# A change to a kernel

A Trainium2 kernel in raw Bass. Each change is traced through the code before it is run; then its result is given, and at the end why.

## The inputs

From the reference program:

~~~python
D_MODEL = 1024
BATCH = 1
SEQ = 256
DEPTH = 2
CTX_LEN = 256
GRID_W = 64
N_HEADS = 8
HEAD_DIM = 64
ATT_W = N_HEADS * HEAD_DIM
WIN_ROWS = 8
WIN_COLS = 16
HY_W = 512
HY_ORDER = 2
HY_SHORT = 3
HY_EMB = 33
HY_BANDS = (HY_EMB - 1) // 2
HY_FILT = 64
HY_DECAY_TARGET = 1e-2
HY_FAST_PCT = 0.3
HY_SLOW_PCT = 1.5
HY_MAX_DECAY = math.log(HY_DECAY_TARGET) / HY_FAST_PCT
HY_MIN_DECAY = math.log(HY_DECAY_TARGET) / HY_SLOW_PCT
HY_DECAY_SHIFT = 0.05
PROJ_W = 3 * ATT_W + 3 * HY_W + 2 * D_MODEL
D_FF = 2816
N_EXPERTS = 8
TOP_K = 2
N_DENSE = (DEPTH + 1) // 2
N_MOE = DEPTH // 2
N_MOD = 6
EPS = 1e-6
kernel_name = "hybrid_na_hyena_moe_dit_block"
_drawn_inputs = setup_inputs
def setup_inputs(seed: int = 0) -> dict:
    key = jax.random.key(seed)
    ks = jax.random.split(key, 32)
    f32 = jnp.float32
    def nrm(k, shape, s):
        return s * jax.random.normal(k, shape, f32)
    D = D_MODEL
    return {
        'x': nrm(ks[0], (BATCH, SEQ, D), 1.0),
        'c': nrm(ks[1], (BATCH, D), 1.0),
        'ctx': nrm(ks[2], (BATCH, CTX_LEN, D), 1.0),
        'c_ctx': nrm(ks[3], (D,), 1.0),
        'w_mod': nrm(ks[4], (DEPTH, D, N_MOD * D), 0.5 * D ** -0.5),
        'b_mod': nrm(ks[5], (DEPTH, N_MOD * D), 0.02),
        'norm1_g': 1.0 + nrm(ks[6], (DEPTH, D), 0.02),
        'norm2_g': 1.0 + nrm(ks[7], (DEPTH, D), 0.02),
        'w_in': nrm(ks[8], (DEPTH, D, PROJ_W), D ** -0.5),
        'rpb': nrm(ks[9], (DEPTH, N_HEADS, 2 * WIN_ROWS - 1, 2 * WIN_COLS - 1), 0.1),
        'hy_conv_w': nrm(ks[10], (DEPTH, HY_SHORT, 3 * HY_W), HY_SHORT ** -0.5),
        'hy_conv_b': nrm(ks[11], (DEPTH, 3 * HY_W), 0.02),
        'hy_w1': nrm(ks[12], (DEPTH, HY_EMB, HY_FILT), HY_EMB ** -0.5),
        'hy_b1': nrm(ks[13], (DEPTH, HY_FILT), 0.1),
        'hy_w2': nrm(ks[14], (DEPTH, HY_FILT, HY_FILT), HY_FILT ** -0.5),
        'hy_b2': nrm(ks[15], (DEPTH, HY_FILT), 0.1),
        'hy_w3': nrm(ks[16], (DEPTH, HY_FILT, HY_ORDER * HY_W), 0.05 * HY_FILT ** -0.5),
        'hy_freq': 1.0 + nrm(ks[17], (DEPTH, 2, HY_FILT), 0.02),
        'hy_bias': nrm(ks[18], (DEPTH, HY_ORDER, HY_W), 0.5),
        'w_pa': nrm(ks[19], (DEPTH, ATT_W, D), ATT_W ** -0.5),
        'w_pb': nrm(ks[20], (DEPTH, HY_W, D), HY_W ** -0.5),
        'w_o': nrm(ks[21], (DEPTH, D, D), D ** -0.5),
        'ffn_w1': nrm(ks[22], (N_DENSE, D, D_FF), D ** -0.5),
        'ffn_w3': nrm(ks[23], (N_DENSE, D, D_FF), D ** -0.5),
        'ffn_w2': nrm(ks[24], (N_DENSE, D_FF, D), D_FF ** -0.5),
        'moe_router': nrm(ks[25], (N_MOE, D, N_EXPERTS), D ** -0.5),
        'moe_w1': nrm(ks[26], (N_MOE, N_EXPERTS, D, D_FF), D ** -0.5),
        'moe_w3': nrm(ks[27], (N_MOE, N_EXPERTS, D, D_FF), D ** -0.5),
        'moe_w2': nrm(ks[28], (N_MOE, N_EXPERTS, D_FF, D), D_FF ** -0.5),
        'final_g': 1.0 + nrm(ks[29], (D,), 0.02),
    }
def setup_inputs(seed=0):
    import zlib
    import numpy as np
    out = dict(_drawn_inputs(seed))
    spreads = {}
    factors = {'norm1_g': 6.966,
     'norm2_g': 15.917,
     'rpb': 48.185,
     'hy_conv_b': 8.0,
     'hy_b1': 3.435,
     'hy_b2': 2.899,
     'hy_freq': 8.0,
     'final_g': 8.87}
    for name, (base, spread) in spreads.items():
        noise = np.random.default_rng([zlib.crc32(name.encode()), seed]).standard_normal(out[name].shape)
        drawn = base * np.exp(spread * noise) if base else spread * noise
        out[name] = __import__('jax').numpy.asarray(drawn.astype(out[name].dtype))
    for name, factor in factors.items():
        out[name] = (out[name] * factor).astype(out[name].dtype)
    return out
~~~

## The kernel

This version passes the check below. Parts that the changes do not touch are left out, as marked.

~~~python
import math
from contextlib import ExitStack
import numpy as np
import concourse.bass as bass
from concourse import mybir
F32 = mybir.dt.float32
R32 = mybir.dt.float32r
U32 = mybir.dt.uint32
ALU = mybir.AluOpType
ACT = mybir.ActivationFunctionType
AX = mybir.AxisListType.X
P = 128
D = 1024
DK = D // P
L = 256
TOK = 2 * L
# ... lines 17 to 19 left out
HEADS, HD = 8, 64
GRID, WIN = 64, 16
# ... lines 22 to 24 left out
NE = 8
BLK = 256
# ... lines 27 to 32 left out
NEG = -1e30
# ... lines 34 to 40 stand in the diff
SMALL_AT = {name: sum(c for _, c in SMALL[:i]) for i, (name, _) in enumerate(SMALL)}
N_SMALL = sum(c for _, c in SMALL)
POS_AT, FW1_AT, FW2_AT, FB_AT, N_MLP = 0, 256, 384, 448, 452
MOD_U, U_U, QKV_U, MERGE_U, WO_U, UP_U, DOWN_U = 24, 6, 6, 16, 4, 22, 16
MRING = 4
MCH = 48
MTRIPS = MOD_U // MRING
MODB, MTB = 4, 5
# ... lines 49 to 51 left out
SHIFT1, SCALE1, GATE1, SHIFT2, SCALE2, GATE2 = range(6)
# ... lines 53 to 57 left out
CAP, GRP = 96, 32
# ... lines 59 to 65 left out
SHORT = (1, 4, 7)
LONG_FROM = len(SHORT)
GATHERS = ((0, 1), (2, 3, 4), (5, 6, 7))
GATHER_STEPS = (4, 8, 8)
# ... lines 70 to 92 left out
def build(nc, t, out):
    base, n_units = unit_bases()
    top = ExitStack()
    with top:
        def sem(name):
            return top.enter_context(nc.semaphore(name))
# ... lines 99 to 107 left out
        X = sb(top, "x_residual", [P, DK, TOK])
# ... lines 109 to 114 left out
        ident = part_of("ident")
# ... lines 116 to 122 left out
        place_key, place_at, short_from = part_of("place_key"), part_of("place_at"), part_of("short_from")
        router = part_of("moe_router", "p (k e) -> p k e", k=DK)
        ones = sb(top, "ones", [P, P])
        eps = sb(top, "eps", [P, 1])
        unused = sb(top, "unused", [P, 1])
        svec = sb(top, "svec", [P, DK, P // MRING])
        mod = sb(top, "modulation", [P, 2 * MCH, 2])
        na1 = sb(top, "norm1_scale", [P, DK, 2])
        na2 = sb(top, "norm2_scale", [P, DK, 2])
        rs = sb(top, "rms", [P, TOK])
        mrow = rs[:, 0:BLK]
        sq = sb(top, "squares", [P, 2, TOK])
        act1 = sb(top, "filter_act", [P, L + 1])
        lone = sb(top, "lone_taps", [P, 8])
        PS = top.enter_context(nc.psum_tensor("psum", [P, 8, 512], F32))
        st = ExitStack()
        raw = sb(st, "raw_units", [P, 2, 2048])
        WH = sb(st, "units_hi", [P, 2, 2048], R32)
        WL = sb(st, "units_lo", [P, 2, 2048], R32)
        m1 = ExitStack()
        mring = sb(m1, "mod_units", [P, MRING, 2048])
# ... lines 144 to 148 left out
        HL = sb(st, "h_lo", [P, DK, TOK], R32)
# ... lines 150 to 167 left out
        def mod_rows(l, i):
            return mrow if l or 2 <= i < LATE_TRIP else mrow0[:]
# ... lines 170 to 193 left out
        bias = place("att_bias", 52, [P, HEADS, 6 * GRID])
        mask = place("att_mask", 64, [P, 6 * GRID])
        S = place("scores", 75, [P, 2, TOK])
# ... lines 197 to 203 left out
        MH = place("merged_hi", 51, [P, DK, TOK], R32)
        ML = place("merged_lo", 67, [P, DK, TOK], R32)
        part = place("hyena_part", 28, [P, DK, TOK])
# ... lines 207 to 214 left out
        def at(name, kb, shape, dt=F32):
            with ExitStack() as here:
                if kb:
                    sb(here, "gap_" + name, [P, int(kb * 256)])
                return sb(here, name, shape, dt)
        ering = [at(f"expert_units{n}", kb, [P, 2048]) for n, kb in enumerate(SLOTS_KB)]
        HTH = at("moe_h_tokens_hi", 32, [P, 2, D], R32)
        HTL = at("moe_h_tokens_lo", 40, [P, 2, D], R32)
        tri = at("before", 124, [P, P])
        iot = at("iota", 124.5, [P, ROUNDS * CAP])
        logits = at("logits", 126.5, [P, 2, NE])
# ... lines 226 to 230 left out
        msk = at("chosen", 127.0625, [P, 2, NE])
        wex = at("expert_weight", 127.125, [P, 2, NE])
        over = at("overflow", 127.1875, [P, NE])
        overi = at("overflow_flag", 127.25, [P, NE], mybir.dt.int32)
        rank = at("rank", 127.3125, [P, 2, NE])
# ... lines 236 to 242 stand in the diff
        gate_rows = at("gate2_rows", 141.5, [P, D])
        final_rows = at("final_rows", 145.5, [P, D])
# ... lines 245 to 253 left out
        key = at("place_keys", 162.0, [P, NE])
        place_of = at("places", 162.03125, [P, NE])
        order_f = at("expert_order_f", 162.0625, [P, NE])
        order_i = at("expert_order", 162.09375, [P, NE], mybir.dt.int32)
        rank_at = at("rank_by_place", 162.125, [P, 2, NE])
        late = at("rank_is_late", 162.1875, [P, 2, NE])
# ... lines 260 to 265 stand in the diff
        consts_in = sem("consts_in")
# ... lines 267 to 273 left out
        unit_done = sem("unit_done")
        evac = sem("evac")
# ... lines 276 to 282 left out
        md_pe = sem("md_pe")
        md_row, md_tr, md_out = sem("md_row"), sem("md_turn"), sem("md_out")
        setup_done = sem("setup_done")
        f_pe, f_po, f_ac, f_dv = (sem("f_" + s) for s in ("pe", "po", "ac", "dv"))
        n_sq, n_pe, n_rt = sem("n_sq"), sem("n_pe"), sem("n_rt")
        n_add = sem("n_add")
        n_t, n_hi, n_lo = sem("n_t"), sem("n_hi"), sem("n_lo")
# ... lines 290 to 302 left out
        o_ready = sem("o_ready")
# ... lines 304 to 309 stand in the diff
        p_sel = sem("p_sel")
        e_in = [sem(f"e_in{n}") for n in range(RING)]
        e_use, e_silu, e_mid, e_t = (sem("e_" + s) for s in ("use", "silu", "mid", "turned"))
        z_d, e_y = sem("z_down"), sem("e_out")
        y_gated, y_high, y_low, sc_pe, sc_ev = (sem("scatter_" + s) for s in ("gated", "hi", "lo", "pe", "ev"))
        x_pe, x_act, x_dve, gate_ready = (sem("x_" + s) for s in ("turned", "act", "dve", "gate_diag"))
        p_tr, p_selT = sem("p_tr"), sem("p_selT")
        rows_sent, row_ready, final_in = (sem("row_" + s) for s in ("sent", "index", "final"))
        row_in = [[sem(f"row_in{c_}{j_}") for j_ in range(2)] for c_ in range(2)]
        t_sq, t_sum, t_bias, t_root = (sem("t_" + s) for s in ("sq", "sum", "bias", "root"))
        g_pe, g_act, g_dve = (sem("g_" + s) for s in ("pe", "act", "dve"))
# ... lines 321 to 330 left out
        evb, n = [{}, {}], 0
# ... lines 332 to 337 left out
        att_steps = [[(qc, h) for qc in range(2 * l, 4) for h in range(HEADS)] for l in range(2)]
# ... lines 339 to 345 stand in the diff
            return sq[:, it % 2, 0:L] if q else scaled[:, k, s * L:(s + 1) * L]
# ... lines 347 to 366 left out
        def gather_steps_before(g, i):
            return sum(GATHER_STEPS) * g + sum(GATHER_STEPS[:i])
        def gather_out(i, j):
# ... lines 370 to 381 stand in the diff
            return PS[:, 0, :].rearrange("p (j t) -> p j t", j=2) if l else PS[:, 0:2, :]
# ... lines 383 to 397 left out
            def load(u, s, dst, src):
                sp.dma_start(dst, src).then_inc(raw_in[s], 16)
# ... lines 400 to 507 left out
        def _(pool):
            def load(dst, src, s):
                pool.dma_start(dst, src).then_inc(s, 16)
# ... lines 511 to 528 left out
            for l in range(2):
# ... lines 530 to 548 left out
                for k in range(1, pooled[2 * l + 1]):
                    square_add(2 * l + 1, k)
# ... lines 551 to 558 stand in the diff
                    pool.indirect_dma_start(to[:, c, :], None, expert_rows,
                                            bass.IndirectOffsetOnAxis(ap=row_i[:, 2 * c + j:2 * c + j + 1], axis=0)).then_inc(row_in[c][j], 16)
        @block.scalar
        def _(act):
            A = nc.scalar.activation
# ... lines 564 to 579 left out
            def norm_square(q, k):
                c0 = norm_c0[q]
                if 2 <= k < pooled[q] + 2:
                    act.wait_ge(n_add, adds_before[q] + max(1, k - 2))
                elif 8 * q + k >= 2:
                    act.wait_ge(n_pe, 8 * q + k - 1)
                slot = k % 2
                A(sq[:, slot, c0:TOK], X[:, k, c0:TOK], ACT.Square).then_inc(n_sq, 1)
            def root_table():
                A(unused[:], eps[:, 0:1], ACT.Sqrt)
            def norm_root(q):
                c0 = norm_c0[q]
                act.wait_ge(n_pe, 8 * q + 8)
                A(rs[:, c0:TOK], PS[:, 7, c0:TOK], ACT.Sqrt, bias=eps[:, 0:1], scale=1.0 / D).then_inc(n_rt, 1)
            def norm_hi(q, shift, hh, first=0, count=2 * DK):
                mb = MCH * (q // 2) + shift * DK
                todo = norm_items(q)
                for j in range(first, min(first + count, len(todo))):
                    k, s = todo[j]
                    it = items_before[q] + j
                    act.wait_ge(n_t, it + 1)
                    if q == 0:
                        act.wait_ge(md_out, 2)
                    dst = hh[:, k, 0:L] if q == 3 else hh[:, k, s * L:(s + 1) * L]
                    A(dst, norm_in(q, k, s, it), ACT.Identity,
                      bias=mod[:, mb + k, s:s + 1]).then_inc(n_hi, 1)
# ... lines 606 to 616 left out
            for l in range(2):
# ... lines 618 to 744 left out
                for i in range(4):
# ... lines 746 to 758 left out
                    A(MH[:, 2 * i:2 * i + 2, c0:TOK], sg[:, :, c0:TOK], ACT.Identity, scale=0.5).then_inc(m_hi, 1)
                act.wait_ge(n_lo, items_before[2 * l + 1])
                root_table()
# ... lines 762 to 772 stand in the diff
                    A(srows[:], srows[:], ACT.Silu).then_inc(rows_ready, 1)
# ... lines 774 to 783 left out
                    for m in range(DK):
                        for n in range(2):
                            u = b["down"] + 2 * m + n + 2
                            hi(u, n, u // 2, 11 * P if m < DK - 1 else 2048)
# ... lines 788 to 808 stand in the diff
                    if n:
                        act.wait_ge(e_mid, n)
                    A(sil[:, 0:rounds(g, e), 0:FF_W[r]], up_out(0, FF_W[r])[:, 0:rounds(g, e)], ACT.Silu).then_inc(e_silu, 1)
# ... lines 812 to 815 left out
                def high(e):
                    s, n = scatters_before(g, e), slots(g, e)
                    for i, (a, b) in enumerate(PIECES):
                        act.wait_ge(y_gated, 3 * s + i + 1)
# ... lines 820 to 830 stand in the diff
                        act.wait_ge(p_tr, 4 * g - 3 + q + 1 if g else 1)
                        if g:
                            A(selTs[0:CAP, 2 * q:2 * q + 2, :], PS[0:CAP, 6 + q % 2, :].rearrange("p (e t) -> p e t", e=2), ACT.Copy).then_inc(p_selT, 1)
                        else:
                            A(selT[0:CAP, 0, :], PS[0:CAP, 7, 0:L], ACT.Copy).then_inc(p_selT, 1)
                gathered(0)
# ... lines 837 to 850 stand in the diff
# ... lines 851 to 876 left out
        def _(dve):
# ... lines 878 to 907 left out
            def mod_row(l, i):
                dve.wait_ge(md_pe, MRING * trip(l, i) + MRING)
                V_.tensor_copy(mod_rows(l, i), mod_rows_out(l, i)).then_inc(md_row, 1)
            def mod_out(l, i):
                dve.wait_ge(md_tr, trip(l, i) + 1)
                m = bass.ds(MCH * l + 2 * MRING * CHUNK_AT[i], 2 * MRING)
                turned = mod_turn_out(l, i).rearrange("p (j n x) -> p n j x", j=2, n=MRING)[:, :, :, 0:2]
                TT(mod[:, m, :].rearrange("p (n j) s -> p n j s", j=2), turned,
                   bmod[:, m].rearrange("p (n j) -> p n j", j=2).unsqueeze(3).to_broadcast([P, MRING, 2, 2]),
                   ALU.add).then_inc(md_out, 1)
# ... lines 918 to 937 left out
            def norm_reciprocal(q):
                c0 = norm_c0[q]
                dve.wait_ge(n_rt, q + 1)
                link(V_.reciprocal(rs[:, c0:TOK], rs[:, c0:TOK]))
# ... lines 942 to 977 left out
            for l in range(2):
# ... lines 979 to 1166 left out
                for i in range(4):
# ... lines 1168 to 1177 left out
                    TT(sg[:, :, c0:TOK], sg[:, :, c0:TOK], part[:, 2 * i:2 * i + 2, c0:TOK], ALU.add).then_inc(m_sum, 1)
                    merge_lo(8 + 2 * i + 3)
                    dve.wait_ge(m_hi, 4 * l + i + 1)
                    STT(ML[:, 2 * i:2 * i + 2, c0:TOK], sg[:, :, c0:TOK], 0.5, MH[:, 2 * i:2 * i + 2, c0:TOK].bitcast(F32),
                        ALU.mult, ALU.subtract).then_inc(m_lo, 1)
                for n in range(WO_U):
                    dve.wait_ge(unit_done, b["wo"] + n + 1)
                    for j in range(2):
                        for s in range(l, 2):
                            m = 2 * n + j
                            cols = slice(s * L, (s + 1) * L)
                            last = STT(X[:, m, cols], PS[:, 2 * (n % 2) + j, cols], mod[:, MCH * l + GATE1 * DK + m, s:s + 1],
                                       X[:, m, cols], ALU.mult, ALU.add)
# ... lines 1191 to 1198 stand in the diff
                    mod_row(0, LATE_TRIP)
# ... lines 1200 to 1211 left out
                    for m in range(DK):
# ... lines 1213 to 1225 left out
                        if m == DK - 2:
# ... lines 1227 to 1244 stand in the diff
            for c in range(2):
                last = V_.max_index(ti[:, c, :], tv[:, c, :], logits[:, c, :])
# ... lines 1247 to 1252 left out
            TT(gt[:, :, 0:1], tv[:, :, 1:2], tv[:, :, 0:1], ALU.subtract).then_inc(r_top, 1)
            dve.wait_ge(r_mask, 1)
            link(TS(rank[:], msk[:], -1000.0, 1000.0, ALU.mult, ALU.add))
# ... lines 1256 to 1268 stand in the diff
            by_place(rank_at[:], rank[:])
            link(TT(late[:], rank_at[:], short_from.unsqueeze(1).to_broadcast([P, 2, NE]), ALU.is_ge))
# ... lines 1271 to 1301 left out
            def row_bias_of(n):
# ... lines 1303 to 1311 stand in the diff
            def experts(g):
# ... lines 1313 to 1319 stand in the diff
                    dve.wait_ge(e_use, done_at(g, e, "up3", r))
# ... lines 1321 to 1396 left out
                def added(e, h):
                    s = scatters_before(g, e)
                    for c in range(2):
# ... lines 1400 to 1402 left out
                        STT(XT[:, c, h * 512:(h + 1) * 512], PS[:, 2 * h + c, :], wex[:, c, e:e + 1], XT[:, c, h * 512:(h + 1) * 512],
                            ALU.mult, ALU.add).then_inc(sc_ev, 1)
                def rows_added():
                    for j, rows in enumerate((first_row, second_row)):
# ... lines 1407 to 1417 stand in the diff
                    dve.wait_ge(p_tr, 4 * g - 3)
                for i in range(NE // 2):
                    pair = [P, 2, 2, CAP]
                    TT(sel[:, :, 2 * i:2 * i + 2, :], iot[:, g * CAP:(g + 1) * CAP].unsqueeze(1).unsqueeze(1).to_broadcast(pair),
                       each_expert(rank_at[:, :, 2 * i:2 * i + 2], pair), ALU.is_equal).then_inc(p_sel, 1)
                    if i == 0:
                        if g == 0:
                            tokens_lo(1)
# ... lines 1426 to 1431 stand in the diff
                for e in range(NE):
                    if e:
                        turned(e - 1, 2)
# ... lines 1435 to 1444 stand in the diff
                    turned(e, 1)
# ... lines 1446 to 1467 left out
        def _(pe):
            MM, TR = nc.tensor.matmul, nc.tensor.transpose
            def mm3(o, wh, wl, xh, xl, first, last):
                MM(o, wh, xh, start=first, stop=False)
                MM(o, wh, xl, start=False, stop=False)
                return MM(o, wl, xh, start=False, stop=last)
            def ready(u):
                pe.wait_ge(lo_done, u + 1)
            def cols(s, k, j):
                a = k * BLK + j * P
                return slice(a, a + P)
            def features(s, banks, c0, xh, xl, ks=range(DK), wk=None):
                for j in range(2):
                    for n, k in enumerate(ks):
                        w = n if wk is None else wk + n
                        last = mm3(PS[:, banks + j, c0:TOK], WH[:, s, cols(s, w, j)], WL[:, s, cols(s, w, j)],
                                   xh[:, k, c0:TOK], xl[:, k, c0:TOK], n == 0, n == len(ks) - 1)
                return last
            def norm_sums(q, ks=range(DK)):
                c0 = norm_c0[q]
                for k in ks:
                    if k < pooled[q] - 1:
                        continue
                    if k == pooled[q] - 1:
                        pe.wait_ge(n_add, adds_before[q] + pooled[q] - 1)
                        MM(PS[:, 7, c0:TOK], ones[:], square_sum(q), start=True, stop=False).then_inc(n_pe, pooled[q])
# ... lines 1494 to 1504 stand in the diff
                        pe.wait_ge(m0_in[u], 16 * i)
                    else:
                        pe.wait_ge(m_in[u], 16)
                    for k in range(2 * u, 2 * u + 2):
                        for n in range(MRING):
                            a = k % 2 * D + n * BLK
                            last = MM(mod_rows_out(l, i)[n * rows:(n + 1) * rows], svec[:, k, :],
                                      mslot(l, i, u)[:, a:a + BLK], start=k == 0, stop=k == DK - 1)
                    last.then_inc(md_pe, 1)
            def mod_turn(l, i):
                pe.wait_ge(md_row, trip(l, i) + 1)
                if l or i:
                    pe.wait_ge(md_out, trip(l, i))
                for j in range(2):
                    last = TR(mod_turn_out(l, i)[:, j * P:(j + 1) * P], mod_rows(l, i)[:, j * P:(j + 1) * P], ident)
                last.then_inc(md_tr, 1)
# ... lines 1521 to 1604 left out
            for l in range(2):
# ... lines 1606 to 1783 left out
                for i in range(4):
# ... lines 1785 to 1800 left out
                        pe.wait_ge(g_part, 4 * l + 4)
# ... lines 1802 to 1807 stand in the diff
                    if n == 0:
                        for k in range(DK):
                            if k % 2 == 0:
                                pe.wait_ge(m_lo, 4 * l + 1 + k // 2)
                            for j in range(2):
# ... lines 1813 to 1823 stand in the diff
                    pe.wait_ge(evac, evb[0]["wo"] + WO_U)
                    streamed(1, 0).then_inc(unit_done, 1)
# ... lines 1826 to 1837 left out
                    for m in range(DK):
                        pe.wait_ge(evac, evb[l]["down"] + m - 1)
                        for s in range(2):
# ... lines 1841 to 1848 left out
                            last.then_inc(unit_done, 1)
                            if s == 0 and m:
                                norm_sums(2, [m - 1])
# ... lines 1852 to 1875 stand in the diff
                def gather(i):
                    first, n = GATHERS[i][0], len(GATHERS[i])
                    kp, before = DK // GATHER_STEPS[i], gather_steps_before(g, i)
                    for j in range(GATHER_STEPS[i]):
# ... lines 1880 to 1885 stand in the diff
                            pe.wait_ge((g_act, g_dve)[j], before // 2)
# ... lines 1887 to 1899 left out
                def up(e, kind, r):
# ... lines 1901 to 1908 left out
                    for u in range(4):
                        arrived(n + u)
                        W = ering[(n + u) % RING][:, 0:8 * w].rearrange("p (k c f) -> p k c f", k=2, c=4)
# ... lines 1912 to 1919 left out
                def down(e, r):
# ... lines 1921 to 1925 left out
                    for u in range(units_of("down", r)):
# ... lines 1927 to 1929 left out
                        W = ering[(n + u) % RING][:].rearrange("p (k c f) -> p k c f", k=2, c=4)
# ... lines 1931 to 1938 left out
                def last_down():
                    e, E = NE - 1, NE * g + NE - 1
                    n = unit_at(g, e, "down", 2)
                    for rr in range(rounds(g, e)):
                        for u in range(3):
# ... lines 1944 to 1947 left out
                            W = ering[(n + u) % RING][:].rearrange("p (k c f) -> p k c f", k=2, c=4)
# ... lines 1949 to 1958 left out
                def scatter(e):
# ... lines 1960 to 1963 left out
                    for h in range(2):
# ... lines 1965 to 1968 left out
                        for i, Y, ready in ((0, YH, y_high), (1, YL, y_low)):
                            pe.wait_ge(ready, 3 * s + (1, 3)[h])
                            for c in range(2):
                                ins = MM(PS[:, 2 * h + c, :], sel_turned(g, e)[0:rows, c * P:(c + 1) * P], Y[0:rows, h * 512:(h + 1) * 512],
# ... lines 1973 to 1990 stand in the diff
                        if g == 0:
                            pe.wait_ge(p_sel, NE // 2)
                            pe.wait_ge(x_dve, 3)
                            for c in range(2):
                                ins = TR(PS[0:CAP, 7, c * P:(c + 1) * P], sel[:, c, NE - 1, :].bitcast(F32), ident)
                        else:
                            pe.wait_ge(p_sel, NE // 2 * g + q + 1)
                            if q < 2:
                                pe.wait_ge((g_act, g_dve)[q], gather_steps_before(g, 1) // 2)
                            else:
                                pe.wait_ge(p_selT, 4 * g - 3 + q - 1)
                            for j in range(2):
                                for c in range(2):
# ... lines 2004 to 2026 stand in the diff
                    if e + 1 in GATHER_AT:
                        gather(GATHER_AT[e + 1])
# ... lines 2029 to 2040 left out
        self.eng, self.sem, self.n, self.i, self.per = eng, sem, 0, None, 0
# ... lines 2042 to 2046 left out
    def link(self, ins):
        ins.then_inc(self.sem, 1)
        self.n += 1
        self.eng.wait_ge(self.sem, self.n if self.i is None else self.n + self.per * self.i)
# ... lines 2051 to 2098 left out
        row, key = np.divmod(np.arange(6 * GRID), GRID)
# ... lines 2100 to 2153 left out
~~~

## The check

Each version is built for the chip and then run in the instruction-level simulator with its race detector on. The run must end, and the outputs must be finite and agree with the reference within bounds. A version can fail by a data race, a semaphore race, a deadlock, NaN or inf, wrong values, a read of memory that it has not written, or a refusal by the build. The simulator fills memory that was never written with NaN and refuses most reads of bytes that still belong to an earlier tile.

## Change 1, to the kernel above

~~~diff
--- before.py
+++ after.py
@@ -34,7 +34,7 @@
 MAGIC = 1.5 * 2.0 ** 23
 TWO_PI_PARTS = (6.28125, 0.0019350051879882812, 3.0199157663446036e-07)
 PI_CLIP = 3.1415925
-HTB = (1, 2, 3, 0)
+XTB = (4, 5, 0, 1)
 SMALL = (("cc", 2 * DK), ("ident", P), ("b_mod", 96), ("norm1_g", 2 * DK), ("norm2_g", 2 * DK),
          ("hy_conv_w", 72), ("hy_conv_b", 24), ("lone_decay", 8), ("row_base", NE), ("row_limit", NE),
          ("place_key", NE), ("place_at", NE), ("short_from", NE), ("moe_router", DK * 8))
@@ -236,7 +236,6 @@
         expert_rows = nc.dram_tensor("expert_rows", (rows_before(NE - 1), D), F32, kind="Internal").ap()
         mid = at("expert_mid", 127.5, [P, ROUNDS, BLK])
         midT = at("expert_midT", 130.5, [P, 8, CAP])
-        mo_h = at("moe_h", 133.5, [P, DK, L])
         selT = at("scatter", 30, [P, 1, L], R32)
         XT = at("x_tokens", 133.5, [P, 2, D])
         YO = at("expert_out", 104, [P, D])
@@ -260,6 +259,14 @@
         below = at("keys_below", 127.5, [P, NE, NE])
         at_place = at("expert_at_place", 127.75, [P, NE, NE])
         spread = at("by_place", 128.0, [P, 2, NE, NE])
+        router_n = at("router_scaled", 128.5, [P, DK, NE])
+        router_s = at("router_shifted", 128.75, [P, DK, NE])
+        tok_sums = at("token_square_parts", 129.0, [P, 2, 3])
+        tok_sum = at("token_square_sums", 129.0625, [P, 2])
+        tok_root = at("token_roots", 129.125, [P, 2])
+        tok_scale = at("token_scales", 129.1875, [P, 2])
+        logit_shift = at("logit_shift", 129.25, [P, NE])
+        shift_sum = at("router_shift_sum", 129.3125, [P, NE])
         sil = at("expert_silu", 149.5, [P, ROUNDS, BLK])
         G = at("gathered", 152.5, [P, DK, 3, CAP])
         sel = at("select", 24, [P, 2, NE, CAP], R32)
@@ -304,6 +311,8 @@
         r_pe, r_mask, r_rank, r_ev, h_tr, h_ev, h_lo = (sem("r_" + s) for s in
             ("pe", "mask", "rank", "ev", "htr", "hev", "hlo"))
         r_top = sem("r_top")
+        router_ready, shift_ready, tok_sq, tok_sum_ready, tok_root_ready, tok_ready = (sem("r_" + s) for s in
+            ("scaled", "shift", "sq", "sum", "root", "scale"))
         flag_ready = sem("flag_ready")
         order_ready = sem("order_ready")
         r_cnt = sem("r_cnt")
@@ -339,7 +348,7 @@
         def spectrum_bank(l, q):
             return (q + 2) % 8 if l else (0, 1, 2, 3, 6, 7)[q % 6]
         norm_c0 = [0, 0, 0, L, L, L]
-        pooled = [0, 6, 6, 6, 0, 0]
+        pooled = [0, 6, 6, 0, 0, 0]
         adds_before = [sum(c - 1 for c in pooled[:q] if c) for q in range(6)]
         items_before = [0, 16, 32, 48, 56]
         def norm_in(q, k, s, it):
@@ -370,12 +379,18 @@
             n, kp = len(GATHERS[i]), DK // GATHER_STEPS[i]
             return G[:, kp * j:kp * (j + 1), 0:n, :], \
                 PS[:, 6 + j % 2, 0:kp * n * CAP].rearrange("p (k e s) -> p k e s", k=kp, e=n)
+        def gather_evictions(i, j):
+            kp = DK // GATHER_STEPS[i]
+            to, of = gather_out(i, j)
+            for kk in range(kp):
+                k = kp * j + kk
+                yield to[:, kk], of[:, kk], na2[:, k, 1:2], mod[:, MCH + SHIFT2 * DK + k, 1:2]
         def trip(l, i):
             return MTRIPS if l else i
         def mod_rows_out(l, i):
-            return PS[:, 6 if (l, i) == (1, MTRIPS - 1) else MODB, 0:BLK]
+            return PS[:, 7 if (l, i) == (1, MTRIPS - 1) else MODB, 0:BLK]
         def mod_turn_out(l, i):
-            return PS[:, 6, BLK:2 * BLK] if (l, i) == (1, MTRIPS - 1) else PS[:, MTB, 0:BLK]
+            return PS[:, 3, 0:BLK] if (l, i) == (1, MTRIPS - 1) else PS[:, MTB, 0:BLK]
         def up_out(bank, w):
             return PS[:, bank:bank + 2, :].rearrange("p b (r f) -> p (b r) f", f=BLK)[:, 0:ROUNDS, 0:w]
         def att_gates(l):
@@ -551,8 +566,9 @@
             pool.wait_ge(unit_done, base[1]["wo"])
             load(tri[:], t["tri"], bias_in)
             load(iot[:], t["iota"], bias_in)
+            pool.wait_ge(g_pe, GATHER_STEPS[0])
+            load(final_rows[:], t["final_rows"], final_in)
             pool.wait_ge(row_ready, 1)
-            load(final_rows[:], t["final_rows"], final_in)
             pool.wait_ge(rows_sent, 16 * (NE - 1))
             for j, to in enumerate((first_row, second_row)):
                 for c in range(2):
@@ -762,11 +778,12 @@
                 for n in range(WO_U):
                     if l == 0 or n < 2:
                         hi(b["wo"] + n + 2, n % 2, b["wo"] // 2 + (n + 2) // 2)
-                    act.wait_ge(evac, evb[l]["wo"] + n + 1)
-                    for k in range(2 * n, 2 * n + 2):
-                        norm_square(2 * l + 1, k)
-                norm_root(2 * l + 1)
+                    if l == 0:
+                        act.wait_ge(evac, evb[l]["wo"] + n + 1)
+                        for k in range(2 * n, 2 * n + 2):
+                            norm_square(2 * l + 1, k)
                 if l == 0:
+                    norm_root(1)
                     norm_hi(1, SHIFT2, HH)
                     act.nop().then_inc(up_silu, 1)
                     act.wait_ge(rows_in, 16)
@@ -788,21 +805,34 @@
                         act.wait_ge(evac, evb[0]["down"] + m + 1)
                         norm_square(2, m)
                 else:
-                    act.wait_ge(unit_done, n_units)
-                    norm_hi(3, SHIFT2, mo_h)
+                    for part, pair, c, a, b_, to in ((0, 1, 0, 0, 512, 0), (0, 1, 1, 0, 512, 512), (1, 2, 0, 0, 256, 0), (1, 2, 1, 0, 256, 256), (2, 3, 0, 256, 512, 512), (2, 3, 1, 256, 512, 768)):
+                        act.wait_ge(h_tr, 2 * pair + c + 1)
+                        if part:
+                            act.wait_ge(tok_sq, part)
+                        A(sq[:, to // TOK, to % TOK:to % TOK + b_ - a], PS[:, XTB[2 * (pair // 2) + c], a:b_], ACT.Square,
+                          accum_out=tok_sums[:, c, part:part + 1]).then_inc(tok_sq, 1)
+                    act.wait_ge(tok_sum_ready, 1)
+                    A(tok_root[:], tok_sum[:], ACT.Sqrt, bias=eps[:, 0:1], scale=1.0 / D).then_inc(tok_root_ready, 1)
             def tokens_hi(hf):
                 for c in range(2):
-                    act.wait_ge(h_tr, 2 * hf + c + 1)
-                    A(HTH[:, c, hf * 512:(hf + 1) * 512], PS[:, HTB[2 * hf + c], :], ACT.Copy).then_inc(h_ev, 1)
+                    A(HTH[:, c, hf * 512:(hf + 1) * 512], PS[:, XTB[2 * hf + c], :], ACT.Identity,
+                      scale=tok_scale[:, c:c + 1]).then_inc(h_ev, 1)
+            act.wait_ge(tok_ready, 1)
             for hf in range(2):
                 tokens_hi(hf)
+            for c in range(2):
+                A(XT[:, c, 512:D], PS[:, XTB[2 + c], :], ACT.Copy).then_inc(x_act, 1)
+            act.wait_ge(md_pe, MRING * MTRIPS + MRING)
+            A(mod_rows(1, MTRIPS - 1), mod_rows_out(1, MTRIPS - 1), ACT.Copy).then_inc(md_row, 1)
             act.wait_ge(r_top, 1)
             A(gt[:, :, 1:2], gt[:, :, 0:1], ACT.Exp).then_inc(r_ev, 1)
             def experts(g):
                 def gathered(i):
                     for j in range(0, GATHER_STEPS[i], 2):
                         act.wait_ge(g_pe, gather_steps_before(g, i) + j + 1)
-                        A(*gather_out(i, j), ACT.Copy).then_inc(g_act, 1)
+                        for to, of, scale, shift in gather_evictions(i, j):
+                            last = A(to, of, ACT.Identity, bias=shift, scale=scale)
+                        last.then_inc(g_act, 1)
                 def silu(e, r):
                     n = ROUNDS * (NE * g + e) + r
                     act.wait_ge(e_use, done_at(g, e, "up1", r))
@@ -820,11 +850,8 @@
                         if s and i == 0:
                             act.wait_ge(sc_pe, 4 * s)
                         A(YH[0:n, a:b], YO[0:n, a:b], ACT.Copy).then_inc(y_high, 1)
-                def tokens_turned():
-                    for c in range(2):
-                        act.wait_ge(x_pe, 2 * c + 1)
-                        A(XT[:, c, 0:4 * P], PS[:, 6, :], ACT.Copy).then_inc(x_act, 1)
-                    act.wait_ge(x_pe, 5)
+                def gates_spread():
+                    act.wait_ge(x_pe, 1)
                     A(gate_rows[:, 0:4 * P], PS[:, 6, :], ACT.Copy).then_inc(x_act, 1)
                 def select_turned():
                     for q in range(4 if g else 1):
@@ -837,14 +864,17 @@
                 for e in range(NE):
                     silu(e, 0)
                     if e == 0:
-                        if g == 0:
-                            tokens_turned()
-                        select_turned()
+                        if g:
+                            select_turned()
                     elif g:
                         high(e - 1)
                     else:
+                        if e == 1:
+                            gates_spread()
                         rows_out(e - 1)
                     silu(e, 1)
+                    if g == 0 and e == 1:
+                        select_turned()
                     silu(e, 2)
                     if e + 1 in GATHER_AT:
                         gathered(GATHER_AT[e + 1])
@@ -1191,8 +1221,16 @@
                     last.then_inc(evac, 1)
                     if l == 0 or n < 2:
                         lo(b["wo"] + n + 2, n % 2)
-                norm_reciprocal(2 * l + 1)
+                    if l and n == 0:
+                        shift2 = mod[:, MCH + SHIFT2 * DK:MCH + (SHIFT2 + 1) * DK, 1]
+                        TT(router_n[:], router, na2[:, :, 1].unsqueeze(2).to_broadcast([P, DK, NE]), ALU.mult).then_inc(router_ready, 1)
+                        link(TT(router_s[:], router, shift2.unsqueeze(2).to_broadcast([P, DK, NE]), ALU.mult))
+                        V_.tensor_reduce(shift_sum[:], router_s[:].rearrange("p k e -> p e k"), AX, ALU.add).then_inc(router_ready, 1)
+                    if l and n == 2:
+                        dve.wait_ge(shift_ready, 1)
+                        V_.tensor_copy(logit_shift[:], PS[:, 7, 0:NE])
                 if l == 0:
+                    norm_reciprocal(1)
                     norm_lo(1, SHIFT2, na2, HH, HL)
                     for credit in (up_mid, up_lo):
                         dve.nop().then_inc(credit, 1)
@@ -1227,18 +1265,25 @@
                             rows_biased(SHIFT1, GATE1, 0, BOTH_ROWS)
                     dve.wait_ge(md_rows, 2)
                 else:
-                    norm_lo(3, SHIFT2, na2, None, None)
-                    mod_row(1, MTRIPS - 1)
+                    dve.wait_ge(tok_sq, 6)
+                    V_.tensor_reduce(tok_sum[:], tok_sums[:], AX, ALU.add).then_inc(tok_sum_ready, 1)
+                    dve.wait_ge(tok_root_ready, 1)
+                    V_.reciprocal(tok_scale[:], tok_root[:]).then_inc(tok_ready, 1)
+                    dve.wait_ge(tok_ready, 1)
             def tokens_lo(hf):
                 for c in range(2):
                     dve.wait_ge(h_ev, 2 * hf + c + 1)
-                    TT(HTL[:, c, hf * 512:(hf + 1) * 512], PS[:, HTB[2 * hf + c], :],
-                       HTH[:, c, hf * 512:(hf + 1) * 512].bitcast(F32), ALU.subtract).then_inc(h_lo, 1)
+                    if hf:
+                        dve.wait_ge(x_act, c + 1)
+                    STT(HTL[:, c, hf * 512:(hf + 1) * 512], PS[:, XTB[2 * hf + c], :], tok_scale[:, c:c + 1],
+                        HTH[:, c, hf * 512:(hf + 1) * 512].bitcast(F32), ALU.mult, ALU.subtract).then_inc(h_lo, 1)
             def each_expert(ap, shape):
                 return ap.unsqueeze(3).to_broadcast(shape)
             dve.wait_ge(bias_in, 16 * 6)
             dve.wait_ge(r_pe, 1)
-            link(V_.tensor_copy(logits[:], PS[:, 4:6, 0:NE]))
+            for c in range(2):
+                last = STT(logits[:, c, :], PS[:, 6, c * NE:(c + 1) * NE], tok_scale[:, c:c + 1], logit_shift[:], ALU.mult, ALU.add)
+            link(last)
             for c in range(2):
                 last = V_.max(tv[:, c, :], logits[:, c, :])
             link(last)
@@ -1256,13 +1301,12 @@
             square, twice = [P, NE, NE], [P, 2, NE, NE]
             tokens_lo(0)
             dve.wait_ge(r_cnt, 1)
-            link(STT(key[:], PS[:, 4, 0:NE], float(NE), place_key, ALU.mult, ALU.add))
+            link(STT(key[:], PS[:, 2, 0:NE], float(NE), place_key, ALU.mult, ALU.add))
             link(TT(below[:], key[:].unsqueeze(1).to_broadcast(square), key[:].unsqueeze(2).to_broadcast(square), ALU.is_lt))
             link(V_.tensor_reduce(place_of[:], below[:], AX, ALU.add))
             link(TT(at_place[:], place_of[:].unsqueeze(1).to_broadcast(square), place_at.unsqueeze(2).to_broadcast(square), ALU.is_equal))
-            mod_out(1, MTRIPS - 1)
             dve.wait_ge(r_rank, 1)
-            link(TT(rank[:], rank[:], PS[:, 5, 0:2 * NE].rearrange("p (c e) -> p c e", c=2), ALU.add))
+            link(TT(rank[:], rank[:], PS[:, 3, 0:2 * NE].rearrange("p (c e) -> p c e", c=2), ALU.add))
             def by_place(dst, src):
                 link(TT(spread[:], src.unsqueeze(2).to_broadcast(twice), at_place[:].unsqueeze(1).to_broadcast(twice), ALU.mult))
                 link(V_.tensor_reduce(dst, spread[:], AX, ALU.add))
@@ -1303,9 +1347,9 @@
                 dve.wait_ge(t_sq, n)
                 TS(row_bias[:], row_sum[:, 0, :], 1.0 / D, EPS, ALU.mult, ALU.add).then_inc(t_bias, 1)
             def overflow():
-                dve.wait_ge(r_cnt, 1)
-                link(TS(over[:], place_of[:], LONG_FROM - 0.5, float(GRP), ALU.is_lt, ALU.mult))
-                link(TT(over[:], over[:], PS[:, 4, 0:NE], ALU.add))
+                link(TS(order_f[:], place_of[:], LONG_FROM - 0.5, float(GRP), ALU.is_lt, ALU.mult))
+                link(TT(over[:], key[:], place_key, ALU.subtract))
+                link(STT(over[:], over[:], 1.0 / NE, order_f[:], ALU.mult, ALU.add))
                 link(V_.tensor_reduce(over[:, 0:1], over[:], AX, ALU.max))
                 TS(overi[:, 0:1], over[:, 0:1], CAP + 0.5, None, ALU.is_gt).then_inc(flag_ready, 1)
                 dve.wait_ge(flag_ready, 1)
@@ -1313,7 +1357,9 @@
                 def gathered(i):
                     for j in range(1, GATHER_STEPS[i], 2):
                         dve.wait_ge(g_pe, gather_steps_before(g, i) + j + 1)
-                        V_.tensor_copy(*gather_out(i, j)).then_inc(g_dve, 1)
+                        for to, of, scale, shift in gather_evictions(i, j):
+                            last = TS(to, of, scale, shift, ALU.mult, ALU.add)
+                        last.then_inc(g_dve, 1)
                 def product(e, r):
                     n = ROUNDS * (NE * g + e) + r
                     dve.wait_ge(e_silu, n + 1)
@@ -1407,11 +1453,11 @@
                         for c in range(2):
                             dve.wait_ge(row_in[c][j], 16)
                             link(STT(XT[:, c, :], rows[:, c, :], row_w[:, c, j:j + 1], XT[:, c, :], ALU.mult, ALU.add))
-                def tokens_turned():
+                def first_halves():
                     for c in range(2):
-                        dve.wait_ge(x_pe, 2 * c + 2)
-                        V_.tensor_copy(XT[:, c, 4 * P:D], PS[:, 7, :]).then_inc(x_dve, 1)
-                    dve.wait_ge(x_pe, 6)
+                        V_.tensor_copy(XT[:, c, 0:4 * P], PS[:, XTB[c], :]).then_inc(x_dve, 1)
+                def gates_spread():
+                    dve.wait_ge(x_pe, 2)
                     V_.tensor_copy(gate_rows[:, 4 * P:D], PS[:, 7, :]).then_inc(x_dve, 1)
                 if g:
                     dve.wait_ge(e_use, N_EXPERT_UNITS * g)
@@ -1426,6 +1472,7 @@
                             expert_order()
                         gathered(0)
                         if g == 0:
+                            mod_out(1, MTRIPS - 1)
                             gate_weights()
                             overflow()
                             gate_spread()
@@ -1435,10 +1482,12 @@
                     product(e, 0)
                     if e == 0:
                         if g == 0:
-                            tokens_turned()
+                            first_halves()
                     elif g:
                         parted(e - 1)
                     else:
+                        if e == 1:
+                            gates_spread()
                         gated(e - 1)
                     turned(e, 0)
                     product(e, 1)
@@ -1494,11 +1543,11 @@
                         continue
                     pe.wait_ge(n_sq, 8 * q + k + 1)
                     MM(PS[:, 7, c0:TOK], ones[:], sq[:, k % 2, c0:TOK], start=k == 0, stop=k == DK - 1).then_inc(n_pe, 1)
-            def mod_units(l, i):
+            def mod_units(l, i, first=0, end=MRING):
                 if l or i:
                     pe.wait_ge(md_row, trip(l, i))
                 rows = P // MRING
-                for u in range(MRING):
+                for u in range(first, end):
                     if l:
                         pe.wait_ge(m2_in[u], 16)
                     elif i:
@@ -1802,6 +1851,20 @@
                     if i >= 2:
                         pe.wait_ge(m_sum, 4 * l + i - 1)
                     features(1, bank + 2, c0, OAH, OAL, range(4)).then_inc(unit_done, 1)
+                def tokens_turn(pair):
+                    pe.wait_ge(evac, evb[1]["wo"] + pair + 1)
+                    if pair == WO_U - 1:
+                        pe.wait_ge(tok_sq, 4)
+                    for c in range(2):
+                        for m in (2 * pair, 2 * pair + 1):
+                            last = TR(PS[:, XTB[2 * (m // 4) + c], m % 4 * P:(m % 4 + 1) * P], X[:, m, L + c * P:L + (c + 1) * P], ident)
+                        last.then_inc(h_tr, 1)
+                    for m in (2 * pair, 2 * pair + 1):
+                        for c in range(2):
+                            last = MM(PS[:, 6, c * NE:(c + 1) * NE], X[:, m, L + c * P:L + (c + 1) * P], router_n[:, m, :],
+                                      start=m == 0 and c == 0, stop=m == DK - 1, skip_group_check=True)
+                    if pair == WO_U - 1:
+                        last.then_inc(r_pe, 1)
                 for n in range(WO_U):
                     ready(b["wo"] + n)
                     pe.wait_ge(evac, evb[l]["wo"] + n - 1)
@@ -1813,11 +1876,23 @@
                                 last = mm3(PS[:, j, c0:TOK], WH[:, 0, cols(0, k, j)], WL[:, 0, cols(0, k, j)],
                                            MH[:, k, c0:TOK], ML[:, k, c0:TOK], k == 0, k == DK - 1)
                     else:
-                        last = features(n % 2, 2 * (n % 2), c0, MH, ML)
+                        for j in range(2):
+                            if l and j:
+                                if n == 1:
+                                    pe.wait_ge(router_ready, 2)
+                                    MM(PS[:, 7, 0:NE], ones[:], shift_sum[:], start=True, stop=True).then_inc(shift_ready, 1)
+                                tokens_turn(n - 1)
+                            for k in range(DK):
+                                last = mm3(PS[:, 2 * (n % 2) + j, c0:TOK], WH[:, n % 2, cols(n % 2, k, j)], WL[:, n % 2, cols(n % 2, k, j)],
+                                           MH[:, k, c0:TOK], ML[:, k, c0:TOK], k == 0, k == DK - 1)
                     last.then_inc(unit_done, 1)
-                    if n:
-                        norm_sums(2 * l + 1, (2 * n - 2, 2 * n - 1))
-                norm_sums(2 * l + 1, (DK - 2, DK - 1))
+                    if n and l == 0:
+                        norm_sums(1, (2 * n - 2, 2 * n - 1))
+                if l:
+                    mod_units(1, MTRIPS - 1, 0, 1)
+                    tokens_turn(WO_U - 1)
+                else:
+                    norm_sums(1, (DK - 2, DK - 1))
                 if l == 0:
                     mod_units(0, LATE_TRIP)
                     ready(b["up"])
@@ -1852,24 +1927,13 @@
                         if m == DK - 2:
                             pe.wait_ge(md_use, BOTH_ROWS)
                             filter_taps(1)
-            mod_units(1, MTRIPS - 1)
-            pe.wait_ge(n_rt, 4)
-            for k in range(DK):
-                pe.wait_ge(n_hi, items_before[3] + k + 1)
-                for c in range(2):
-                    last = MM(PS[:, 4 + c, 0:NE], mo_h[:, k, c * P:(c + 1) * P], router[:, k, :], start=k == 0, stop=k == DK - 1)
-                if k == DK - 1:
-                    last.then_inc(r_pe, 1)
-                for c in range(2):
-                    turned = TR(PS[:, HTB[2 * (k // 4) + c], k % 4 * P:(k % 4 + 1) * P], mo_h[:, k, c * P:(c + 1) * P], ident)
-                    if k % 4 == 3:
-                        turned.then_inc(h_tr, 1)
-            mod_turn(1, MTRIPS - 1)
+            mod_units(1, MTRIPS - 1, 1, 3)
             pe.wait_ge(r_mask, 1)
-            MM(PS[:, 4, 0:NE], ones[:], msk[:, 0, :], start=True, stop=False)
-            MM(PS[:, 4, 0:NE], ones[:], msk[:, 1, :], start=False, stop=True).then_inc(r_cnt, 1)
-            MM(PS[:, 5, 0:2 * NE], tri[:], msk[:].rearrange("p c e -> p (c e)"), start=True, stop=True)
-            MM(PS[:, 5, NE:2 * NE], ones[:], msk[:, 0, :], start=False, stop=True, skip_group_check=True).then_inc(r_rank, 1)
+            MM(PS[:, 2, 0:NE], ones[:], msk[:, 0, :], start=True, stop=False)
+            MM(PS[:, 2, 0:NE], ones[:], msk[:, 1, :], start=False, stop=True).then_inc(r_cnt, 1)
+            MM(PS[:, 3, 0:2 * NE], tri[:], msk[:].rearrange("p c e -> p (c e)"), start=True, stop=True)
+            MM(PS[:, 3, NE:2 * NE], ones[:], msk[:, 0, :], start=False, stop=True, skip_group_check=True).then_inc(r_rank, 1)
+            mod_units(1, MTRIPS - 1, 3, 4)
             pe.wait_ge(h_ev, 2)
             pe.wait_ge(h_lo, 2)
             def experts(g):
@@ -1880,6 +1944,8 @@
                         if i == 0 and g == 0 and j == 2:
                             pe.wait_ge(h_ev, 4)
                             pe.wait_ge(h_lo, 4)
+                        if g == 0 and i == 0 and j == 1:
+                            pe.wait_ge(md_row, MTRIPS + 1)
                         if j >= 2:
                             pe.wait_ge((g_act, g_dve)[j % 2], (before + j) // 2)
                         elif before:
@@ -1973,18 +2039,11 @@
                                          start=i == 0, stop=i == 1)
                                 if i:
                                     ins.then_inc(sc_pe, 1)
-                def tokens_turn():
-                    for q in range(4):
-                        pe.wait_ge((g_act, g_dve)[q % 2], gather_steps_before(g, 1) // 2)
-                        if q >= 2:
-                            pe.wait_ge((x_act, x_dve)[q % 2], q // 2)
-                        for kk in range(4):
-                            c = L + q // 2 * P
-                            ins = TR(PS[:, 6 + q % 2, kk * P:(kk + 1) * P], X[:, q % 2 * 4 + kk, c:c + P], ident)
-                        ins.then_inc(x_pe, 1)
+                def gates_spread():
+                    pe.wait_ge(g_act, gather_steps_before(g, 1) // 2)
+                    pe.wait_ge(g_dve, gather_steps_before(g, 1) // 2)
                     pe.wait_ge(gate_ready, 1)
                     for h in range(2):
-                        pe.wait_ge((x_act, x_dve)[h], 2)
                         MM(PS[:, 6 + h, :], ones[:], gate_diag[:, 4 * h:4 * h + 4, :].rearrange("p k f -> p (k f)"), start=True, stop=True).then_inc(x_pe, 1)
                 def select_turn():
                     for q in range(4 if g else 1):
@@ -2004,23 +2063,28 @@
                                     ins = TR(PS[0:CAP, 6 + q % 2, j * L + c * P:j * L + (c + 1) * P], sel[:, c, 2 * q + j, :].bitcast(F32), ident)
                         ins.then_inc(p_tr, 1)
                 pe.wait_ge(p_sel, NE // 2 * g + 1)
+                gather(0)
                 if g == 0:
-                    pe.wait_ge(md_out, MTRIPS + 1)
-                gather(0)
+                    mod_turn(1, MTRIPS - 1)
+                    pe.wait_ge(x_act, 2)
                 for e in range(NE):
                     up(e, "up1", 0)
+                    if g == 0 and e == 0:
+                        pe.wait_ge(md_out, MTRIPS + 1)
                     up(e, "up3", 0)
+                    if g == 0 and e == 1:
+                        gates_spread()
                     if e:
                         down(e - 1, 2)
                         if g:
                             scatter(e - 1)
                             pe.wait_ge(sc_ev, 4 * scatters_before(g, e))
-                    else:
-                        if g == 0:
-                            tokens_turn()
+                    elif g:
                         select_turn()
                     up(e, "up1", 1)
                     up(e, "up3", 1)
+                    if g == 0 and e == 1:
+                        select_turn()
                     down(e, 0)
                     up(e, "up1", 2)
                     up(e, "up3", 2)
~~~

### Trace

**1. Hunks in diff order.**
- `HTB` becomes `XTB = (4, 5, 0, 1)`, a bank table.
- `mo_h` is removed (133.5 KiB, where `XT` also lies).
- `router_n` to `shift_sum` are new, at 128.5 to 129.34 KiB.
- Six new semaphores: `router_ready` to `tok_ready`.
- `pooled[3]` goes from 6 to 0.
- `gather_evictions` is new. Last mod trip: rows move from bank 6 to bank 7, turn output from bank 6 to bank 3.
- Pool: `final_rows` loads after `g_pe >= 4`, not after `row_ready`.
- ACT: norm 3 is removed; token squares, scaled `HTH`, the `XT` second halves and the last mod row copy are added.
- DVE: `router_n`, `shift_sum`, `logit_shift` inside the WO loop; token scale; logits from bank 6; counts from banks 2 and 3; `overflow` from `key`; `mod_out` after `gathered(0)`.
- PE: `tokens_turn` inside WO; mod units split 0, 1-2, 3; the gate spread and, for g = 0, the select turn move to e = 1.

**2. New small tiles.** `spread` is 2·8·8·4 = 512 bytes from 128.0, ending at 128.5. `router_n` is 256 bytes, to 128.75; `router_s` runs to 129.0. `tok_sums` is 24 bytes against a 64-byte gap; `logit_shift` and `shift_sum` are 32 bytes each, the first ending before 129.3125. Of the `at` tiles they share bytes only with `mid` (127.5 to 130.5), which is written later, in the experts. What occupied 128.5 KiB during WO rests on left-out `place` lines.

**3. Norm 3 removal.** Do its counts survive? `norm_root` runs for q = 0, 1, 2, and q = 2 waits `n_rt >= 3`, which those supply. The pool loop for l = 1 becomes `range(1, 0)`, empty. The printed PE wait `n_rt, 4` is removed too. `n_lo` for l = 1 waits 48, untouched. The counts agree.

**4. Token turns and squares.** `tokens_turn(pair)` puts pairs 0, 1 in banks 4, 5 and pairs 2, 3 in banks 0, 1. Pair 2 runs at n = 3, j = 1, after `evac >= wo+3`, so the n = 2 reads of banks 0, 1 are over. Pair 3 writes columns 256-511 of banks ACT reads for part 1; `pe.wait_ge(tok_sq, 4)` covers both part-0 and both part-1 squares. The `sq` targets: part 1 reuses slot 0 after `tok_sq >= 1`, part 2 reuses slot 1 after `tok_sq >= 2`. The three parts sum 512 + 256 + 256 features. This holds.

**5. Logits.** Bank 6 takes 16 columns, `start` only at m = 0, c = 0. The Trainium skill's PSUM page states that a start clears the written bits of the whole bank over the quadrants written, so c = 1 finds clear bits and overwrites, and later m accumulate. The value is scale·Σx·na2·router + Σshift·router, the same algebra as before. `shift_sum` is reduced over k, then summed over partitions by `ones`.

**6. Bank 7 in layer 1, users in order.** PE, at n = 1, j = 1:
`MM(PS[:, 7, 0:NE], ones[:], shift_sum[:], ...).then_inc(shift_ready, 1)`.
It waits `router_ready >= 2`, and both increments come on DVE after the n = 0 evacuation. No cycle: PE needs only n = 0 evacuated.
DVE, at n = 2: `dve.wait_ge(shift_ready, 1)` then `V_.tensor_copy(logit_shift[:], PS[:, 7, 0:NE])`.
PE, after the loop: `mod_units(1, MTRIPS - 1, 0, 1)`, which writes `mod_rows_out(1, 5)`, now `PS[:, 7, 0:256]`, in four 32-partition strips with `start=k == 0`.

**7. Is the DVE read of bank 7 ordered before that PE write?** At n = 2 DVE runs the STTs, then `last.then_inc(evac, 1)`, making `evac` wo+3, and only after that the `tensor_copy`. The copy carries no increment.
PE at n = 3: `ready(wo+3)` concerns `lo`, done in DVE's n = 1 trip. `evac >= wo+2` is n = 1. At j = 1, `tokens_turn(2)` waits `evac >= wo+3`, the increment issued before the copy. Then 24 matmuls, `unit_done`, and `mod_units`.
`mod_units` waits `md_row >= trip(1,5) = 6`, satisfied by layer 0's trips, and `m2_in[0] >= 16`, a DMA completion.
The first signal that implies the copy is done is the n = 3 `evac`, wo+4. PE waits for that in `tokens_turn(3)`, called one line after `mod_units(..., 0, 1)`. The order is missing.

**8. Could something else supply it?** Only the load behind `m2_in[0]` remains, and its issuing lines are left out. It would need to wait for `evac >= wo+4` or something later; nothing printed suggests this, and splitting off unit 0 ahead of `tokens_turn(3)` reads as work meant to fill the wait for that very evacuation. Program order on PE does not hold back DVE. The overlap is in the same bytes, columns 0-7, and the same bank in all four quadrants; the PSUM page calls PE write against VectorE read there a collision. A late copy would also take mod partials as `logit_shift`.

**9. The rest of the mod trip.** `md_pe` reaches 24 + 1 + 2 + 1 = 28; ACT waits 4·6+4 = 28. ACT's `md_row` increment makes 7, after six DVE increments that PE had waited for, so no semaphore ambiguity. Gather step j = 1 waits `md_row >= 7` before reusing bank 7. `mod_turn` into bank 3 follows `gather(0)`, which waits `p_sel`, issued after DVE's rank read of bank 3. `mod_out` makes `md_out` 7 before `up3`. ACT blocks on `md_pe` 28 until PE passes `r_mask`, which DVE raises without ACT's exp; no cycle appears.

**10. Banks 0, 1, 4, 5 at expert start.** PE waits `h_lo >= 4` at gather step 2 and `x_act >= 2` before `up1`, closing banks 0 and 1. `first_halves` reads banks 4 and 5 after `product(0, 0)`; which bank `down` uses is left out, so that place stays undecided. `select_turn` waits `x_dve >= 3` (two halves plus one gate copy), which matches.

**11. `final_rows`.** The load now follows `g_pe >= 4`, hence all WO matmuls on PE. The addresses of `gate_diag` are left out, so nothing is claimed there.

**12. Weighing.** The unordered pair on bank 7, DVE's `logit_shift` copy against PE's first mod unit, is met at the end of layer 1's WO loop, before any expert work. On the printed lines no wait closes it. Counts, algebra and other bank reuses hold. The forecast is a data race, with residual doubt over the hidden `m2_in[0]` load.

Verdict before the run: it fails with a data race (chance of passing: 24 in 100).

### Result

The version failed with a data race.

~~~text
PsumBankConflict: PSUM bank conflict (core 0): PE WRITE(psum) and the earlier DVE READ(psum) both use PSUM bank 7, partitions 0-31, and nothing orders them: the earlier instruction is DVE instruction #735 and engine PE is only synchronized with DVE instructions through #734.
Prior Instruction I-7129 : DVE TensorCopy wait:S[r_shift]>=1 out=[dt.float32@logit_shift_set:[[8, 128], [1, 8]]] in=[dt.float32@psum_set+3584:[[4096, 128], [1, 8]]] 
Current Instruction I-13177 :  PE Matmult wait:S[m2_in0]>=16 out=[dt.float32@psum_set+3584:[[4096, 32], [1, 256]]] in=[dt.float32@expert_units7_set:[[2048, 128], [1, 256]], dt.float32@svec_set:[[256, 128], [1, 32]]] start_tensor_calc=True stop_tensor_calc=False tile_size=(128, 32) tile_position=(0, 0) 
~~~

## Trying a fix

Step 7 found this fault: DVE #735 is the `logit_shift` copy of bank 7, I-13177 the first matmul of `mod_units(1, MTRIPS - 1, 0, 1)`. PE's wait for `evac` wo+3 covers #734 only, so the copy must precede that increment.

~~~diff
--- before.py
+++ after.py
@@ -1227,5 +1227,5 @@
                         link(TT(router_s[:], router, shift2.unsqueeze(2).to_broadcast([P, DK, NE]), ALU.mult))
                         V_.tensor_reduce(shift_sum[:], router_s[:].rearrange("p k e -> p e k"), AX, ALU.add).then_inc(router_ready, 1)
-                    if l and n == 2:
+                    if l and n == 1:
                         dve.wait_ge(shift_ready, 1)
                         V_.tensor_copy(logit_shift[:], PS[:, 7, 0:NE])
~~~

With the copy in trip n = 1, DVE issues it before trip 2's STTs and `evac` wo+3, which PE awaits in `tokens_turn(2)` before `mod_units`. `shift_ready` comes before the n = 1 `unit_done` that DVE already awaited, so no cycle arises, and no count changes. The main risk is a second fault in the rearranged expert start, above all the late reads of banks 4 and 5 in `first_halves`, whose next PE writer is left out. Chance of passing: 62 in 100.

The patched version passed the check.

The run confirms that no race is left in the check; the patched version was not run on a chip. The patch cures the fault: the copy now precedes the `evac` increment that `tokens_turn(2)` awaits. PE's order is untouched, so `mod_units` still runs ahead of `tokens_turn(3)`; swapping those two calls would also order the pair, so moving the copy was not the only cure. The doubt about banks 4 and 5 rested on left-out lines.

## Why change 1 failed

Two engines' accesses to one PSUM bank and the same 32-partition quadrant need an order; the Trainium skill's PSUM page states this, and the check enforces it. Before the change DVE had no `logit_shift` copy to make, and `mod_rows_out` of the last trip was in bank 6.

A chip is exposed too: the page says that hardware does not arbitrate or stall, and that colliding reads mostly return wrong data. Whether PE's work in between usually leaves the copy time to finish is not run.

The trace in hindsight. The trace's forecast of a data race was right. Step 7 decided it and holds.

Step 8 left the load behind `m2_in[0]` open, its issuing lines being unseen. The first result settles that: PE's matmul carries `S[m2_in0]>=16` and is still not ordered after the copy.

Steps 2, 10 and 11 left points open that rested on left-out lines (`place` addresses, the banks of `down`, `gate_diag`). The patched version keeps those parts, so the check finds no fault there; a chip is not run.

To carry over. When a change gives a PSUM bank a new reader or a new writer, find the last read before each write by another engine and check that it carries or comes before some increment, on a compute instruction or drain of the reader's engine, that the writer's engine has waited on, directly or through another engine; a read placed just after that increment is not covered by it.
